# A change to a kernel

A Trainium2 kernel in Tile for eight cores. Each change is traced through the code before it is run; then its result is given, and at the end why.

## The inputs

From the reference program:

~~~python
D_MODEL = 1024
BATCH = 1
SEQ = 512
DEPTH = 2
GRID_W = 64
Q_BLOCK = 128
HEAD_DIM = 64
EPS = 1e-6
A_HEADS = 8
A_KV_HEADS = 2
A_GROUP = A_HEADS // A_KV_HEADS
A_WIDTH = A_HEADS * HEAD_DIM
A_KV_WIDTH = A_KV_HEADS * HEAD_DIM
ROPE_THETA = 10000.0
B_WIDTH = D_MODEL // 2
B_GROUPS = 8
CONV_WIDTH = 31
EVEN_IN = A_WIDTH + 2 * A_KV_WIDTH + 2 * B_WIDTH
EVEN_MIX = A_WIDTH + B_WIDTH
C_HEADS = 8
C_HEAD_DIM = D_MODEL // (2 * C_HEADS)
C_WIDTH = 2 * C_HEADS * C_HEAD_DIM
ODD_IN = 3 * C_WIDTH
REL_BUCKETS = 32
REL_MAX_DIST = 128
MOE_GROUPS = 4
MOE_PER_GROUP = 8
MOE_EXPERTS = MOE_GROUPS * MOE_PER_GROUP
MOE_TOPK = 2
MOE_HIDDEN = 512
MOE_BLOCK = 128
N_EVEN = (DEPTH + 1) // 2
N_ODD = DEPTH // 2
kernel_name = 'hybrid_gqa_conformer_diffattn_hmoe_encoder'
~~~

The reference program's inputs, by name, type and shape, before any split over the cores:

~~~text
x: bfloat16 [1, 512, 1024]
norm_mix: bfloat16 [2, 1024]
norm_ffn: bfloat16 [2, 1024]
norm_final: bfloat16 [1024]
ev_w_in: bfloat16 [1, 1024, 1792]
ev_q_norm: bfloat16 [1, 64]
ev_k_norm: bfloat16 [1, 64]
ev_conv_w: bfloat16 [1, 31, 512]
ev_conv_b: bfloat16 [1, 512]
ev_gn_g: bfloat16 [1, 512]
ev_gn_b: bfloat16 [1, 512]
ev_w_out: bfloat16 [1, 1024, 1024]
od_w_in: bfloat16 [1, 1024, 3072]
od_lam_q1: bfloat16 [1, 64]
od_lam_k1: bfloat16 [1, 64]
od_lam_q2: bfloat16 [1, 64]
od_lam_k2: bfloat16 [1, 64]
od_subln: bfloat16 [1, 128]
od_w_out: bfloat16 [1, 1024, 1024]
rel_bias: bfloat16 [32, 8]
moe_w_group: bfloat16 [2, 1024, 4]
moe_b_group: bfloat16 [2, 4]
moe_w_expert: bfloat16 [2, 1024, 32]
moe_b_expert: bfloat16 [2, 32]
moe_w1: bfloat16 [2, 32, 1024, 512]
moe_w3: bfloat16 [2, 32, 1024, 512]
moe_w2: bfloat16 [2, 32, 512, 1024]
~~~

## The kernel

This version passes the check below. Parts that the changes do not touch are left out, as marked.

~~~python
import math
import numpy as np
import concourse.bass as bass
from concourse import mybir
F32 = mybir.dt.float32
BF = mybir.dt.bfloat16
I32 = mybir.dt.int32
ALU = mybir.AluOpType
ACT = mybir.ActivationFunctionType
AX = mybir.AxisListType
ET = mybir.EngineType
GROUPS = [list(range(8))]
LAM_INIT = 0.8 - 0.6 * math.exp(-0.3)
def input_shard_spec():
    a8 = ("core_a", "core_b", "hbm")
    return {
        "rel_bias": (None, a8),
# ... lines 18 to 30 left out
    large = np.minimum(large, nb - 1)
    return ret + np.where(n < max_exact, n, large)
def _constants():
    p = np.arange(128)
    cb = np.zeros((128, 896), np.float32)
    cb[:, 0:128] = np.eye(128)
    cb[:, 128:256] = 8.0 * (p[:, None] + p[None, :] == 127)
    cb[:, 256:512] = np.arange(1, 257)[None, :]
    cb[:, 512:640] = p[:, None] < (p[None, :] % 64)
    cb[:, 640:768] = 1.0
    cb[:, 768:832] = 1.0 / 64
    cf = np.zeros((128, 536), np.float32)
    cf[:, 0:128] = np.eye(128)
    cf[:, 128:256] = (p[:, None] % 64 == p[None, :] % 64) / 1024.0
    cf[:, 256:288] = np.tile(64.0 * np.arange(4) + 1, 8)[None, :]
    cf[:, 288:352] = (p[:, None] % 64 == np.arange(64)[None, :]) - 1.0 / 64
    cf[:, 352:368] = np.tile(64 + 128.0 * np.arange(4), 4)[None, :]
    cf[:, 368:400] = np.repeat(np.arange(8.0), 4)[None, :]
    cf[:, 400:528] = 1.0
    cf[:, 528:536] = -0.5
    tok = np.arange(512)
# ... lines 52 to 54 left out
    for h, pos in enumerate((tok // 64, tok % 64)):
# ... lines 56 to 65 left out
def kernel(tc, ins, outs):
    import ml_dtypes
    nc = tc.nc
    ins = {k: v[tuple(slice(None) for _ in v.shape)] for k, v in ins.items()}
# ... lines 70 to 83 left out
    V, S, T, P, D = (Ordered(e) for e in (nc.vector, nc.scalar, nc.tensor, nc.gpsimd, nc.sync))
# ... lines 85 to 89 left out
    oh_d = nc.inline_tensor(oh_np.astype(bf), name="coneh")
# ... lines 91 to 94 left out
    with contextlib.ExitStack() as es:
        cpool = es.enter_context(tc.tile_pool(name="consts", bufs=1))
        wpool = es.enter_context(tc.tile_pool(name="weights", bufs=1))
        sp = es.enter_context(tc.tile_pool(name="work", bufs=1))
        sm = es.enter_context(tc.tile_pool(name="small", bufs=1))
        s2p = es.enter_context(tc.tile_pool(name="mid", bufs=2))
        psp = es.enter_context(tc.psum_pool(name="ps", bufs=8))
        def ps(dt=F32):
            return psp.tile([128, 512 if dt == F32 else 1024], dt, tag="ps", name="ps")
        pin[0] = True
        rowa = cpool.tile([8, 128], BF, name="rowa")
        P.dma_start(out=rowa[:], in_=ins["norm_mix"][0:1].rearrange("l (k p) -> (l k) p", p=128))
        rowq = sp.tile([1, 128], BF, name="rowq")
        P.dma_start(out=rowq[:, 0:64], in_=ins["ev_q_norm"])
        P.dma_start(out=rowq[:, 64:128], in_=ins["ev_k_norm"])
        cB = cpool.tile([128, 896], BF, name="cB")
        D.dma_start(out=cB[:], in_=cb_d[:, :])
        win = ins["ev_w_in"][0].rearrange("(k p) n -> p k n", p=128)
        wz = wpool.tile([128, 8, 384], BF, tag="wz", name="wz")
        kvh = pid_sp // 4
        x = ins["x"]
        xf = sp.tile([128, 4, 1024], BF, tag="bigA", name="xf")
        D.dma_start(out=wz[:, :, 0:64], in_=win[:, :, bass.ds(pid_sp * 64, 64)])
        D.dma_start(out=wz[:, :, 64:128], in_=win[:, :, bass.ds(kvh * 64 + 512, 64)])
        for h in range(2):
            D.dma_start(out=xf[:, 2 * h:2 * h + 2, :],
                        in_=x[0, h * 256:(h + 1) * 256, :].rearrange("(c p) d -> p c d", p=128))
        D.dma_start(out=wz[:, :, 128:192], in_=win[:, :, bass.ds(kvh * 64 + 640, 64)])
        rope = sp.tile([128, 2, 4, 64], F32, tag="f1", name="rope")
        D.dma_start(out=rope[:].rearrange("p a c d -> p (a c d)"), in_=rope_d[:, :])
        cF = cpool.tile([128, 536], F32, name="cF")
        D.dma_start(out=cF[:], in_=cf_d[:, :])
        D.dma_start(out=wz[:, :, 192:256], in_=win[:, :, bass.ds(pid_sp * 64 + 768, 64)])
# ... lines 128 to 133 stand in the diff
        rown = sp.tile([1, 1024], BF, tag="hT", name="rown")
        lamv = cpool.tile([1, 4, 64], BF, name="lamv")
        rbc = cpool.tile([32, 1], BF, name="rbc")
        ohs = sp.tile([32, 1024], BF, tag="oneT", name="ohs")
        wrb = sp.tile([128, 2, 8, 36], BF, tag="xb", name="wrb")
        P.dma_start(out=cw2[0:16, 0:64], in_=ins["ev_conv_w"][0, 0:31:2, :])
        P.dma_start(out=cw2[0:15, 64:128], in_=ins["ev_conv_w"][0, 1:31:2, :])
        P.dma_start(out=rows[33:34, 64:128], in_=ins["ev_gn_g"])
        P.dma_start(out=rows[34:35, 64:128], in_=ins["ev_gn_b"])
        P.dma_start(out=rows[35:36, 64:128], in_=ins["ev_conv_b"])
        D.dma_start(out=rows[0:16, :], in_=ins["norm_mix"].rearrange("l (k p) -> (l k) p", p=128))
        D.dma_start(out=rows[16:32, :], in_=ins["norm_ffn"].rearrange("l (k p) -> (l k) p", p=128))
        D.dma_start(out=rows[32:33, :], in_=ins["od_subln"])
        pin[0] = False
        def after(inst, *deps):
            for d in deps:
                tc.add_manual_dep(inst.ins, d.ins.name,
# ... lines 151 to 153 left out
        def load(which, gate=(), depth=2):
            for f in which:
                inst = f()
                after(inst, *gate)
                if len(chain) >= depth:
                    after(inst, chain[-depth])
                chain.append(inst)
# ... lines 161 to 164 left out
        def moe_loads(l, tiles):
            res = []
            for t, n in zip(tiles, ("moe_w1", "moe_w3", "moe_w2")):
                res.append([
                    (lambda t=t, n=n, g=g: D.dma_start(
                        out=t[:, g],
                        in_=ins[n][l, bass.ds(pid_sp + g * 8, 1)].rearrange("o (k p) n -> p (o k) n", p=128)))
# ... lines 172 to 174 left out
        wo = ins["ev_w_out"][0].rearrange("(s r p) n -> s p r n", s=2, p=64)
        moe_w = moe_tiles()
        l1_, l3_, l2_ = moe_loads(0, moe_w)
        pin[0] = True
        load([lambda s=s: D.dma_start(out=wout[s * 64:(s + 1) * 64, :, :], in_=wo[s]) for s in range(2)])
        xown = sp.tile([128, 512], BF, tag="xown", name="xown")
        for dh in range(2):
            D.dma_start(out=xown[dh * 64:(dh + 1) * 64, :],
                        in_=x[0, bass.ds(pid_sp * 64, 64), dh * 512:(dh + 1) * 512])
        rb2 = rowp[:, 0:72].rearrange("o (l n) -> o l n", l=2)
        D.dma_start(out=rb2[:, :, 0:4], in_=ins["moe_b_group"].unsqueeze(0))
        D.dma_start(out=rb2[:, :, 4:36], in_=ins["moe_b_expert"].unsqueeze(0))
        load([l1_[0]], depth=3)
        for l in range(2):
# ... lines 189 to 200 stand in the diff
        flip = [0]
        def evac(out, in_, scale=None):
            flip[0] ^= 1
            if flip[0]:
                if scale is None:
                    V.tensor_copy(out, in_)
                else:
                    V.tensor_scalar(out, in_, scale, None, ALU.mult)
            else:
                if scale is None:
                    S.copy(out, in_)
                else:
                    S.activation(out, in_, ACT.Copy, scale=scale)
        def rsq(ap):
            n = ap.free_size()
            mh = cF[:, 528:528 + n]
            if len(ap.shape) == 3:
                mh = mh.rearrange("p (a b) -> p a b", a=ap.shape[1])
            P.tensor_tensor(ap, ap, mh, ALU.pow)
        def rstd_of(xt):
            junk = sp.tile([128, 512], BF, tag="hp", name="junk")
            ss = sm.tile([128, 1], F32, name="ss")
            S.activation(junk[:], xt, ACT.Square, accum_out=ss[:])
            pq = ps()
            T.matmul(pq[:, 0:1], lhsT=cF[:, 128:256], rhs=ss[:], start=True, stop=True)
            r = sm.tile([128, 1], F32, name="rstd")
            V.tensor_scalar(r[:], pq[:, 0:1], 1e-6, None, ALU.add)
            rsq(r[:])
            return r
        def normalise(pn, pes, smes, ch):
            rse = s2p.tile([128, 1], F32, name="rse")
            V.reciprocal(rse[:], smes[ch][:])
            V.tensor_scalar(pn[:, ch, :], pes[ch][:], rse[:], None, ALU.mult)
        def exchange(dst, src, **kw):
            with tc.collective(replica_groups=GROUPS, shared_outs=[dst], sems=1) as cc:
                (r,) = cc.sems
                n = cc.remote_dma_broadcast_einops(dst, src, remote_sem=r, **kw)
                cc.wait_inc(r, 16, acquire=[dst])
        def warm(n):
            pw = ps()
            was, pin[0] = pin[0], True
            for _ in range(n):
                T.matmul(pw[:], lhsT=identB, rhs=cB[:, 0:512], start=True, stop=True)
            pin[0] = was
        def residual(pd, xres):
            T.matmul(pd[:], lhsT=identF if xres.dtype == F32 else identB, rhs=xres, start=True, stop=False)
        def out_proj(mix, wt, po, name, hook):
            for r in range(8):
                for dh in range(2):
                    mm = T.matmul(po[dh * 64:(dh + 1) * 64, :], lhsT=mix[:, r, :],
# ... lines 251 to 253 left out
            xo = sp.tile([128, 512], F32, tag=name, name=name)
# ... lines 255 to 257 left out
        def moe(l, x1, px1, weights, name, hook, extra=None):
            w1, w3, w2 = weights
            xh = sp.tile([128, 2, 512], BF, tag="f2", name="xh")
            S.copy(xh[:, 0], px1[:])
            V.tensor_tensor(xh[:, 1], x1[:], xh[:, 0], ALU.subtract)
            xT = sp.tile([128, 2, 4, 2, 2, 64], BF, tag="oneh", name="xT")
# ... lines 264 to 277 left out
            msg = sp.tile([128, 512], BF, tag="msg", name="msg")
# ... lines 279 to 299 left out
            nm = sm.tile([128, 2], F32, name="nm")
# ... lines 301 to 309 left out
            V.scalar_tensor_tensor(ex[:], em[:], m8[:, 1:2], ee[:], ALU.is_ge, ALU.mult, accum_out=den[:])
# ... lines 311 to 313 left out
            V.reciprocal(rd[:], dg[:])
            gmsg = sm.tile([128, 32], BF, name="gmsg")
            V.tensor_scalar(gmsg[:], ex[:], rd[:], None, ALU.mult)
            ev = sp.tile([128, 8, 512], BF, tag="bigB", name="ev")
            gev = sm.tile([128, 8, 32], BF, name="gev")
            with tc.collective(replica_groups=GROUPS, shared_outs=[ev[:], gev[:]], sems=2) as cc:
                ra, rb = cc.sems
                cc.remote_dma_broadcast_einops(ev[:], msg[:], remote_sem=ra, repeat="R p f -> S p R f")
                cc.remote_dma_broadcast_einops(gev[:], gmsg[:], remote_sem=rb, repeat="R p f -> S p R f")
                cc.wait_inc(rb, 16, acquire=[gev[:]])
                cc.wait_inc(ra, 16, acquire=[ev[:]])
            psu = ps()
            was, pin[0] = pin[0], True
            residual(psu, x1[:])
# ... lines 328 to 335 stand in the diff
            hook(hk)
            M = sm.tile([128, 9, 4], BF, name="M")
            V.memset(M[:, 8, :], 0.0)
            V.tensor_scalar(M[:, 0:8, :], gl[:], 0.0, None, ALU.is_gt)
            gt = sm.tile([128, 8], BF, name="gt")
            with nc.allow_low_precision(reason="one nonzero term"):
                V.reduce_sum(gt[:], gl[:], axis=AX.X)
            pp = ps()
            pv = pp[:, 0:36].rearrange("p (r e) -> p r e", e=4)
            T.matmul(pv, lhsT=cB[0:64, 512:640], rhs=M[0:64], start=True, stop=False)
            for R in range(8):
                T.matmul(pv[:, R + 1:9, :], lhsT=cB[0:64, 640:768],
                         rhs=M[0:64, R, :].unsqueeze(1).to_broadcast([64, 8 - R, 4]),
                         start=False, stop=(R == 7))
# ... lines 350 to 354 left out
            V.tensor_tensor(t2[:], rk[:, 0:8, :], cF[:, 256:288].rearrange("p (r e) -> p r e", e=4), ALU.add)
# ... lines 356 to 359 left out
            oneh = sp.tile([128, 8, 256], BF, tag="oneh", name="oneh")
# ... lines 361 to 378 left out
            ovs = sm.tile([128, 8], F32, name="ovs")
# ... lines 380 to 404 left out
            for sc in range(2):
                po = ps(BF)
                for R in range(8):
                    T.transpose(po[:, R * 64:(R + 1) * 64], oneh[0:64, R, sc * 128:(sc + 1) * 128], identB[0:64, 0:64])
                evac(oneT[:, sc, :], po[:, 0:512])
                for R in range(8):
                    T.matmul(pgs_[:, sc:sc + 1], lhsT=oneh[0:64, R, sc * 128:(sc + 1) * 128], rhs=gt[0:64, R:R + 1],
                             start=(R == 0), stop=(R == 7))
            V.tensor_copy(gsl[:], pgs_[:, 0:2])
            def act_pair(hT, p1, p3, n):
                for o in range(0, n, 256):
                    q = slice(o, o + 256)
                    th = s2p.tile([128, 256], F32, tag="pe0", name="th")
                    S.activation(th[:], p1[:, q], ACT.Tanh, scale=0.5)
                    sg = s2p.tile([128, 256], F32, tag="pe1", name="sg")
                    V.scalar_tensor_tensor(sg[:], th[:], 1.0, p1[:, q], ALU.add, ALU.mult)
                    V.scalar_tensor_tensor(hT[:, q], sg[:], 0.5, p3[:, q], ALU.mult, ALU.mult)
            hT = sp.tile([128, 4, 4, 64], BF, tag="hT", name="hT")
            for e in range(4):
                ph = ps()
                for j, w in enumerate((w1, w3)):
                    for m in range(4):
                        for k in range(8):
                            T.matmul(ph[:, (j * 4 + m) * 64:(j * 4 + m + 1) * 64],
# ... lines 429 to 434 stand in the diff
                    py = ps()
                    for m in range(4):
                        for q in range(2):
                            T.matmul(py[q * 64:(q + 1) * 64, :], lhsT=hT[:, pr_ * 2 + q, m, :],
                                     rhs=w2[:, pr_ * 2 + q, m, dh * 512:(dh + 1) * 512],
                                     start=(m == 0), stop=(m == 3))
                    evac(ysl[:, pr_, dh * 512:(dh + 1) * 512], py[:], scale=gsl[:, pr_:pr_ + 1])
            ysrc = sp.tile([128, 8, 512], BF, tag="bigA", name="ysrc")
            for s in range(8):
                pc_ = ps()
                for sc in range(2):
                    for dh in range(2):
                        T.matmul(pc_[dh * 64:(dh + 1) * 64, :], lhsT=oneT[:, sc, s * 64:(s + 1) * 64],
                                 rhs=ysl[:, sc, dh * 512:(dh + 1) * 512], start=(sc == 0), stop=(sc == 1))
                evac(ysrc[:, s, :], pc_[:])
            yrec = sp.tile([128, 8, 512], BF, name="yrec")
            ycc = contextlib.ExitStack()
# ... lines 452 to 470 stand in the diff
                for jj, w, q in ((0, w1, slice(0, 512)), (1, w3, slice(0, 256)), (1, w3, slice(256, 512))):
                    for k in range(8):
                        T.matmul(pht[jj][:, q], lhsT=xo[:, k, :],
                                 rhs=w[:, bass.ds(ee_, 1), k, q].rearrange("p o n -> p (o n)"),
                                 start=(k == 0), stop=(k == 7))
                ooT = sp.tile([128, 512], BF, tag="oneT", name="ooT")
                po = lbf
                pgo = lps()
                for R in range(8):
                    T.transpose(po[:, R * 64:(R + 1) * 64], oho[0:64, R, :], identB[0:64, 0:64])
                S.copy(ooT[:], po[:, 0:512])
                for R in range(8):
                    T.matmul(pgo[:, 0:1], lhsT=oho[0:64, R, :], rhs=gt[0:64, R:R + 1], start=(R == 0), stop=(R == 7))
                gso = sm.tile([128, 1], F32, name="gso")
                V.tensor_copy(gso[:], pgo[:, 0:1])
                hs_ = sp.tile([128, 512], BF, tag="hT", name="hs_")
# ... lines 487 to 495 stand in the diff
                    for m in range(4):
                        T.matmul(py[:], lhsT=ho[:, m, :],
                                 rhs=w2[:, bass.ds(ee_, 1), m, dh * 512:(dh + 1) * 512].rearrange("p o n -> p (o n)"),
                                 start=(m == 0), stop=(m == 3))
                    evac(yo[:, dh * 512:(dh + 1) * 512], py[:], scale=gso[:])
                for s in range(8):
                    pc_ = lps()
                    if s % 2:
                        T.matmul(pc_[:], lhsT=identB, rhs=ysrc[:, s, :], start=True, stop=False)
                    for dh in range(2):
                        T.matmul(pc_[dh * 64:(dh + 1) * 64, :], lhsT=ooT[:, s * 64:(s + 1) * 64],
                                 rhs=yo[:, dh * 512:(dh + 1) * 512], start=(s % 2 == 0), stop=True)
                    if s % 2:
                        S.copy(ysrc[:, s, :], pc_[:])
                    else:
                        V.tensor_tensor(ysrc[:, s, :], ysrc[:, s, :], pc_[:], ALU.add)
            (ry,) = cc.sems
# ... lines 513 to 523 stand in the diff
        colA = cpool.tile([128, 8], F32, name="colA")
        V.tensor_copy(colA[:], pa[:, 0:8])
        pr = ps()
        T.matmul(pr[:, 0:128], lhsT=cB[0:1, 640:768], rhs=rowq[:], start=True, stop=True)
        gqk = cpool.tile([128, 128], F32, name="gqk")
        V.tensor_copy(gqk[:], pr[:, 0:128])
        wlo = sp.tile([128, 8, 128], BF, tag="xg", name="wlo")
        whi = sp.tile([128, 8, 320], BF, tag="oneh", name="whi")
        for k in range(8):
            S.activation(whi[:, k, 0:128], wz[:, k, 0:128], ACT.Copy, scale=colA[:, k:k + 1])
# ... lines 534 to 537 left out
        def square_x(ch):
            S.activation(junk4[:], xf[:, ch, :], ACT.Square, accum_out=ss4[:, ch:ch + 1])
        hT0 = sp.tile([128, 8, 512], BF, tag="bigB", name="hT0")
# ... lines 541 to 568 left out
        for ch in range(4):
            pz, c = pzs[ch // 2], ch % 2
# ... lines 571 to 579 left out
        convw = cpool.tile([128, 16, 64], BF, tag="cw", name="convw")
# ... lines 581 to 593 left out
        for ch in range(4):
# ... lines 595 to 597 left out
        mixs = sp.tile([128, 512], BF, tag="mixs", name="mixs")
        hp = sp.tile([128, 544], BF, tag="hp", name="hp")
# ... lines 600 to 615 left out
        def rope_b(g):
# ... lines 617 to 620 left out
            for c in range(2):
                zz = z[:, c, 0:2, :].rearrange("p a (h s j) -> p (a h) s j", h=2, s=2)
                sv = rs[:, c0 + c].rearrange("p a (h s j) -> p (a h) s j", h=2, s=2)
                tv = tb[:, c].rearrange("p a (h s j) -> p (a h) s j", h=2, s=2)
                for s in range(2):
                    V.tensor_tensor(tv[:, :, s, :], zz[:, :, 1 - s, :], sv[:, :, s, :], ALU.mult)
            V.tensor_tensor(ta[:], ta[:], tb[:], ALU.add)
            return ta
        def rope_c(g, ta, between=None):
            c0 = g * 2
            V.tensor_tensor(ta[:], ta[:], st[g][1][:].unsqueeze(3).to_broadcast([128, 2, 2, 64]), ALU.mult)
            for (o, i) in ((0, 0), (2, 1)):
                S.copy(qk[:, c0:c0 + 2, o, :], ta[:, :, i, :])
            if between is not None:
                between()
            V.tensor_tensor(qk[:, c0:c0 + 2, 1:5:3, :], ta[:], qk[:, c0:c0 + 2, 0:3:2, :], ALU.subtract)
            S.copy(qk[:, c0:c0 + 2, 3, :], ta[:, :, 1, :])
# ... lines 638 to 644 stand in the diff
                px = ps(BF)
                for c in range(2):
                    T.transpose(px[0:m, c * 128:(c + 1) * 128],
                                qk[:, g * 2 + c, 2 * a:min(2 * a + 2, 5), :].rearrange("p a d -> p (a d)"), identB)
                (S.copy if a == 1 else V.tensor_copy)(qT[0:m, a, g * 256:(g + 1) * 256], px[0:m, 0:256])
        rope_a(0)
        t0_ = rope_b(0)
        rope_a(1)
# ... lines 653 to 659 stand in the diff
        S.copy(agc[:], pag[:])
        rx = sp.tile([128, 512], F32, tag="f2", name="rx")
        S.copy(rx[:], prx[:])
        P.tensor_tensor(agc[:], agc[:], rx[:], ALU.mult)
        vcopy(0)
        qk_transpose(0)
        warm(4)
        thg = sp.tile([64, 512], F32, tag="f1", name="thg")
        S.activation(thg[:], agc[64:128, :], ACT.Tanh, scale=0.5)
        def conv_in():
            V.scalar_tensor_tensor(hp[0:64, 15:527], thg[:], 1.0, agc[0:64, :], ALU.add, ALU.mult)
            P.tensor_copy(hp[64:128, 14:526], hp[0:64, 15:527])
# ... lines 672 to 696 stand in the diff
                T.transpose(px[:, kc * 128:(kc + 1) * 128], pn[:, ch, kc * 128:(kc + 1) * 128], identB)
            return px
        def pv(ch):
            for kc in range(4):
# ... lines 701 to 708 stand in the diff
            V.reduce_max(mx[:], pSs[ch][:], axis=AX.X)
            nmx = s2p.tile([128, 1], F32, name="nmx")
            V.tensor_scalar(nmx[:], mx[:], -0.125, None, ALU.mult)
            pe = s2p.tile([128, 512], BF, tag="pe0", name="pe")
            sme = s2p.tile([128, 1], F32, name="sme")
# ... lines 714 to 764 stand in the diff
        gbc = cpool.tile([128, 72], F32, name="gbc")
        pr2 = ps()
        T.matmul(pr2[:, 0:72], lhsT=cB[0:1, 640:768], rhs=rowp[:], start=True, stop=True)
        V.tensor_copy(gbc[:], pr2[:, 0:72])
        wrf = sp.tile([128, 2, 8, 36], F32, tag="f1", name="wrf")
        wr = cpool.tile([128, 2, 2, 8, 36], BF, name="wr")
        for l in range(2):
            P.tensor_tensor(wrf[:, l], wrb[:, l],
                            cols[:, 16 + l * 8:24 + l * 8].unsqueeze(2).to_broadcast([128, 8, 36]), ALU.mult)
# ... lines 774 to 780 stand in the diff
                                            in_=wodd[:, :, bass.ds(pid_sp * 128 + i * 1024, 128)]) for i in range(3)]
                 , gate=(mm,))
        late = {}
        def late_constants():
            bv = sp.tile([1, 1024], BF, tag="qkT", name="bv")
            for i in range(2):
                pb = ps()
                T.matmul(pb[0:1, :], lhsT=rbc[:], rhs=ohs[:, i * 512:(i + 1) * 512], start=True, stop=True)
                S.copy(bv[:, i * 512:(i + 1) * 512], pb[0:1, :])
            P.dma_start(out=bvec_d[:, :], in_=bv[:])
            lp = sm.tile([1, 2, 64], F32, name="lp")
            V.tensor_tensor(lp[:], lamv[:, 0:4:2, :], lamv[:, 1:4:2, :], ALU.mult)
            ls = sm.tile([1, 2], F32, name="ls")
            V.reduce_sum(ls[:], lp[:], axis=AX.X)
            le = sm.tile([1, 2], F32, name="le")
            S.activation(le[:], ls[:], ACT.Exp)
            nl = sm.tile([1, 1], F32, name="nl")
            V.scalar_tensor_tensor(nl[:], le[:, 1:2], -LAM_INIT, le[:, 0:1], ALU.add, ALU.subtract)
            pl = ps()
            T.matmul(pl[:, 0:1], lhsT=cF[0:1, 400:528], rhs=nl[:], start=True, stop=True)
            nlam = cpool.tile([128, 1], F32, name="nlam")
            V.tensor_copy(nlam[:], pl[:, 0:1])
            gfin = cpool.tile([128, 512], F32, tag="rg", name="gfin")
            pg = ps()
            for dh in range(2):
                T.matmul(pg[dh * 64:(dh + 1) * 64, :], lhsT=cB[0:1, 640:704],
                         rhs=rown[:, dh * 512:512 + dh * 512], start=True, stop=True)
            S.copy(gfin[:], pg[:])
            toep = cpool.tile([128, 896], BF, tag="cw", name="toep")
            bsrc = bvec_d[:, :]
            P.dma_start(out=toep[:], in_=bass.AP(bsrc.tensor, 0, [[1, 128], [1, 896]]))
            late.update(toep=toep, nlam=nlam, gfin=gfin)
        x1 = out_proj(mix, wout, po_, "x1", w1hook)
# ... lines 814 to 830 stand in the diff
        hsrc = sp.tile([128, 4, 2, 64], BF, tag="msg", name="hsrc")
        V.tensor_tensor(hsrc[:], px[:, 0:512].rearrange("p (c h t) -> p c h t", c=4, h=2),
                        cols[:, 8:16].rearrange("p (h c) -> p c h", h=2).unsqueeze(3).to_broadcast([128, 4, 2, 64]),
                        ALU.mult)
        hall = sp.tile([128, 8, 512], BF, tag="bigA", name="hall")
        exchange(hall[:], hsrc[:].rearrange("p c h t -> p (c h t)"), repeat="R p f -> S p R f")
        h5 = hall[:].rearrange("p r (k t) -> p r k t", k=8)
        def wk(k, i):
            c, dh = k // 2, k % 2
# ... lines 840 to 903 stand in the diff
                T.transpose(px[:, kc * 128:(kc + 1) * 128], pn[:, ch, kc * 128:(kc + 1) * 128], identB)
            eng(pT[:, ch, :], px[:, 0:512])
        def pv1(ch):
            for kc in range(4):
                T.matmul(poo[:, ch * 128:(ch + 1) * 128], lhsT=pT[:, ch, kc * 128:(kc + 1) * 128], rhs=vd[:, kc, :],
# ... lines 909 to 974 stand in the diff
~~~

## The check

Each version is built for the chip and then run in the instruction-level simulator with its race detector on. The run must end, and the outputs must be finite and agree with the reference within bounds. A version can fail by a data race, a semaphore race, a deadlock, NaN or inf, wrong values, a read of memory that it has not written, or a refusal by the build. The simulator fills memory that was never written with NaN and refuses most reads of bytes that still belong to an earlier tile. Tile gives a tile its slot at its first write; tiles of one tag take their slots in the order in which the code first writes them, while other ready work may be reordered; a deadlock over slots is found when the kernel is built.

## Change 1, to the kernel above

~~~diff
--- before.py
+++ after.py
@@ -128,6 +128,8 @@
         D.dma_start(out=wz[:, :, 256:320], in_=win[:, :, bass.ds(pid_sp * 64 + 1280, 64)])
         rows = cpool.tile([36, 128], BF, name="rows")
         V.memset(rows[:], 0.0)
+        qT = sp.tile([128, 3, 512], BF, tag="qkT", name="qT")
+        V.memset(qT[64:128, 2, :], 0.0)
         cw2 = cpool.tile([16, 128], BF, name="cw2")
         V.memset(cw2[:], 0.0)
         rowp = sp.tile([1, 72], BF, name="rowp")
@@ -189,12 +191,12 @@
             D.dma_start(out=wrb[:, l, :, 0:4], in_=ins["moe_w_group"][l].rearrange("(k p) n -> p k n", p=128))
             D.dma_start(out=wrb[:, l, :, 4:36], in_=ins["moe_w_expert"][l].rearrange("(k p) n -> p k n", p=128))
         load([l3_[0]], depth=3)
-        D.dma_start(out=ohs[:], in_=oh_d[:, :])
-        D.dma_start(out=rbc[:], in_=ins["rel_bias"])
+        S.dma_start(out=ohs[:], in_=oh_d[:, :])
+        S.dma_start(out=rbc[:], in_=ins["rel_bias"])
         for i, n in enumerate(("od_lam_q1", "od_lam_k1", "od_lam_q2", "od_lam_k2")):
-            D.dma_start(out=lamv[:, i, :], in_=ins[n])
-        D.dma_start(out=rown[:], in_=ins["norm_final"].unsqueeze(0))
-        load([l1_[1], l3_[1], l1_[2], l3_[2]], depth=3)
+            S.dma_start(out=lamv[:, i, :], in_=ins[n])
+        S.dma_start(out=rown[:], in_=ins["norm_final"].unsqueeze(0))
+        load([l1_[1], l3_[1], l1_[2]], depth=3)
         pin[0] = False
         identB = cB[:, 0:128]
         identF = cF[:, 0:128]
@@ -328,8 +330,7 @@
             pin[0] = was
             if extra is not None:
                 extra()
-            else:
-                warm(5)
+            warm(3 if extra is not None else 6)
             gl = sm.tile([128, 8, 4], F32, name="gl")
             hk = V.tensor_copy(gl[:], gev[:].rearrange("p r (g i) -> p r g i", g=4)[:, :, :, bass.ds(pid_v, 1)]
                           .rearrange("p r g o -> p r (g o)"))
@@ -429,6 +430,12 @@
                                      lhsT=w[:, e, k, m * 128:(m + 1) * 128], rhs=xg[:, k, e * 64:(e + 1) * 64],
                                      start=(k == 0), stop=(k == 7))
                 act_pair(hT[:, e].rearrange("p m s -> p (m s)"), ph[:, 0:256], ph[:, 256:512], 256)
+            oho = sp.tile([128, 8, 128], BF, tag="oneh", name="oho")
+            def overflow_onehot():
+                for R in range(8):
+                    V.tensor_scalar(oho[:, R, :], cB[:, 256:384], ovs[:, R:R + 1], None, ALU.is_equal)
+                V.tensor_scalar(ovs[:], ovs[:], -128.0, None, ALU.add)
+            overflow_onehot()
             ysl = sp.tile([128, 2, 1024], BF, tag="ysl", name="ysl")
             for pr_ in range(2):
                 for dh in range(2):
@@ -452,19 +459,15 @@
             cc = ycc.enter_context(tc.collective(replica_groups=GROUPS, shared_outs=[yrec[:]], sems=1))
             nrv = nc.values_load(eji[0:1, 8:9], min_val=0, max_val=8,
                                  skip_runtime_bounds_check_because="a core has at most 512 tokens over 4 experts")
-            lbf = ps(BF)
-            lbanks = [ps() for _ in range(6)]
+            lbf, lbf2 = ps(BF), ps(BF)
+            lbanks = [ps() for _ in range(5)]
             turn = [0]
             def lps():
                 turn[0] += 1
-                return lbanks[turn[0] % 6]
+                return lbanks[turn[0] % 5]
             with tc.For_i(0, nrv, 1) as j:
                 ee_ = nc.values_load(eji[0:1, bass.ds(j, 1)], engines=(ET.PE,), min_val=0, max_val=3,
                                      skip_runtime_bounds_check_because="expert index of a counted round")
-                oho = sp.tile([128, 8, 128], BF, tag="oneh", name="oho")
-                for R in range(8):
-                    V.tensor_scalar(oho[:, R, :], cB[:, 256:384], ovs[:, R:R + 1], None, ALU.is_equal)
-                V.tensor_scalar(ovs[:], ovs[:], -128.0, None, ALU.add)
                 xo = sp.tile([128, 8, 128], BF, tag="xg", name="xo")
                 gather(oho, 128, xo, lps)
                 pht = [lps(), lps()]
@@ -487,9 +490,10 @@
                 ho = sp.tile([128, 4, 128], BF, tag="f3", name="ho")
                 act_pair(hs_[:], pht[0][:], pht[1][:], 512)
                 for m in range(4):
-                    T.transpose(po[:, 512 + m * 128:640 + m * 128], hs_[:, m * 128:(m + 1) * 128], identB)
+                    T.transpose(lbf2[:, m * 128:(m + 1) * 128], hs_[:, m * 128:(m + 1) * 128], identB)
                 for o in range(2):
-                    evac(ho[:, 2 * o:2 * o + 2].rearrange("p m s -> p (m s)"), po[:, 512 + o * 256:768 + o * 256])
+                    evac(ho[:, 2 * o:2 * o + 2].rearrange("p m s -> p (m s)"), lbf2[:, o * 256:(o + 1) * 256])
+                overflow_onehot()
                 yo = sp.tile([128, 1024], BF, tag="ysl", name="yo")
                 for dh in range(2):
                     py = lps()
@@ -513,11 +517,16 @@
             n = cc.remote_dma_broadcast_einops(yrec[:], ysrc[:], remote_sem=ry, rearrange="R p S f -> S p R f")
             cc.wait_inc(ry, 16, acquire=[yrec[:]])
             ycc.close()
-            for R in range(8):
-                mm = T.matmul(psu[:], lhsT=identB, rhs=yrec[:, R, :], start=False, stop=(R == 7))
+            for R in range(5):
+                mm = T.matmul(psu[:], lhsT=identB, rhs=yrec[:, R, :], start=False, stop=(R == 4))
                 if R == 0:
                     first_y[0] = mm
-            return psu
+            yt = sp.tile([128, 512], F32, tag="f1", name="yt")
+            V.tensor_tensor(yt[:], yrec[:, 5, :], yrec[:, 6, :], ALU.add)
+            V.tensor_tensor(yt[:], yt[:], yrec[:, 7, :], ALU.add)
+            xo = sp.tile([128, 512], F32, tag=name, name=name)
+            V.tensor_tensor(xo[:], yt[:], psu[:], ALU.add)
+            return xo
         pin[0] = True
         pa = ps(BF)
         T.transpose(pa[:, 0:8], rowa[:], identB[0:8, 0:8])
@@ -638,7 +647,6 @@
         def vcopy(g):
             for c in range(2):
                 S.activation(vt[:, g * 2 + c, :], zs[g][:, c, 2, :], ACT.Copy, scale=rs4[:, g * 2 + c:g * 2 + c + 1])
-        qT = sp.tile([128, 3, 512], BF, tag="qkT", name="qT")
         def qk_transpose(g):
             for a in (1, 0, 2):
                 m = 128 if a < 2 else 64
@@ -653,7 +661,8 @@
         cols = cpool.tile([128, 36], F32, name="cols")
         V.tensor_copy(cols[:], pt[:, 0:36])
         gnh = cpool.tile([128, 2], F32, name="gnh")
-        V.tensor_scalar(gnh[:], cols[:, 33:35], 0.5, None, ALU.mult)
+        for hf in range(2):
+            V.tensor_scalar(gnh[hf * 64:(hf + 1) * 64], cols[64:128, 33:35], 0.5, None, ALU.mult)
         rope_c(0, t0_)
         t1_ = rope_b(1)
         agc = sp.tile([128, 512], F32, tag="f3", name="agc")
@@ -672,25 +681,26 @@
         rope_c(1, t1_, conv_in)
         qk_transpose(1)
         vcopy(1)
+        halves = [slice(0, 64), slice(64, 128)]
         pc = ps()
-        T.matmul(pc[64:128, 0:1], lhsT=cF[64:128, 288:352], rhs=cols[64:128, 35:36], start=True, stop=True)
+        for h in halves:
+            T.matmul(pc[h, 0:1], lhsT=cF[64:128, 288:352], rhs=cols[64:128, 35:36], start=True, stop=True)
+        cbc = cpool.tile([128, 1], F32, name="cbc")
+        V.tensor_copy(cbc[:], pc[:, 0:1])
         pT = sp.tile([128, 4, 512], BF, tag="xg", name="pT")
         pn = sp.tile([128, 4, 512], BF, tag="oneh", name="pn")
         pSs = []
-        for ch in range(4):
+        def score(ch):
             pS = ps()
-            T.matmul(pS[:], lhsT=qT[:, 0, ch * 128:(ch + 1) * 128], rhs=qT[:, 1, :], start=True, stop=False)
-            T.matmul(pS[:], lhsT=qT[0:64, 0, ch * 128:(ch + 1) * 128], rhs=qT[0:64, 2, :], start=False, stop=True)
+            for a in (1, 2):
+                T.matmul(pS[:], lhsT=qT[:, 0, ch * 128:(ch + 1) * 128], rhs=qT[:, a, :], start=(a == 1), stop=(a == 2))
             pSs.append(pS)
-        H = slice(64, 128)
-        cbc = cpool.tile([128, 1], F32, name="cbc")
-        V.tensor_copy(cbc[64:128, :], pc[64:128, 0:1])
-        H = slice(64, 128)
         pcv = ps()
-        po = ps()
         def conv(js):
             for j in js:
-                T.matmul(pcv[H, :], lhsT=convw[:, j, :], rhs=hp[:, 2 * j:2 * j + 512], start=(j == 0), stop=(j == 15))
+                for i, h in enumerate(halves):
+                    o = 2 * j + i * 256
+                    T.matmul(pcv[h, 0:256], lhsT=convw[:, j, :], rhs=hp[:, o:o + 256], start=(j == 0), stop=(j == 15))
         def turn_p(ch):
             px = ps(BF)
             for kc in range(4):
@@ -701,8 +711,8 @@
                 T.matmul(po[0:64, ch * 128:(ch + 1) * 128], lhsT=vt[:, kc, :], rhs=pT[:, ch, kc * 128:(kc + 1) * 128],
                          start=(kc == 0), stop=(kc == 3))
         pes, smes = [], []
-        hc = sp.tile([128, 512], F32, tag="f2", name="hc")
-        sqc = sp.tile([128, 512], BF, tag="sqc", name="sqc")
+        hc = sp.tile([128, 256], F32, tag="f2", name="hc")
+        sqc = sp.tile([128, 256], BF, tag="sqc", name="sqc")
         rcv = sm.tile([128, 4], F32, name="rcv")
         def soft(ch):
             mx = s2p.tile([128, 1], F32, name="mx")
@@ -714,51 +724,55 @@
             S.activation(pe[:], pSs[ch][:], ACT.Exp, bias=nmx[:], scale=0.125, accum_out=sme[:])
             pes.append(pe)
             smes.append(sme)
-        conv(range(0, 6))
+        score(0)
+        score(1)
+        conv(range(0, 4))
+        score(2)
+        conv(range(4, 8))
+        score(3)
+        conv(range(8, 16))
         soft(0)
         soft(1)
         normalise(pn, pes, smes, 0)
         soft(2)
+        normalise(pn, pes, smes, 1)
         px0 = turn_p(0)
-        conv(range(6, 10))
-        normalise(pn, pes, smes, 1)
+        S.activation(sqc[:], pcv[:, 0:256], ACT.Square, bias=cbc[:])
         soft(3)
+        pvr = ps()
+        for c in range(4):
+            h = halves[c // 2]
+            T.matmul(pvr[:, c:c + 1], lhsT=sqc[h, (c % 2) * 128:(c % 2) * 128 + 128], rhs=cB[h, 768:769],
+                     start=True, stop=True)
         px1_ = turn_p(1)
-        conv(range(10, 16))
+        V.tensor_scalar(rcv[:], pvr[:, 0:4], 1e-5, None, ALU.add)
+        rsq(rcv[:])
         V.tensor_copy(pT[:, 0, :], px0[:, 0:512])
         normalise(pn, pes, smes, 2)
+        px2_ = turn_p(2)
+        S.activation(hc[:], pcv[:, 0:256], ACT.Identity, bias=cbc[:])
         S.copy(pT[:, 1, :], px1_[:, 0:512])
-        px2_ = turn_p(2)
-        S.activation(sqc[H, :], pcv[H, :], ACT.Square, bias=cbc[H, :])
         normalise(pn, pes, smes, 3)
-        V.tensor_copy(pT[:, 2, :], px2_[:, 0:512])
-        pvr = ps()
+        S.copy(pT[:, 2, :], px2_[:, 0:512])
+        prb = ps()
         for c in range(4):
-            T.matmul(pvr[:, c:c + 1], lhsT=sqc[H, c * 128:(c + 1) * 128], rhs=cB[H, 768:769], start=True, stop=True)
+            T.matmul(prb[halves[c // 2], (c % 2) * 128:(c % 2) * 128 + 128],
+                     lhsT=rcv[:, c:c + 1].to_broadcast([128, 64]), rhs=identF, start=True, stop=True)
         px3_ = turn_p(3)
-        V.tensor_scalar(rcv[:], pvr[:, 0:4], 1e-5, None, ALU.add)
-        rsq(rcv[:])
+        po = ps()
         V.tensor_copy(pT[:, 3, :], px3_[:, 0:512])
-        S.activation(hc[H, :], pcv[H, :], ACT.Identity, bias=cbc[H, :])
         for c in range(4):
             pv(c)
+        rv = sp.tile([128, 256], F32, tag="f3", name="rv")
+        V.scalar_tensor_tensor(hc[:], hc[:], gnh[:, 0:1], prb[:, 0:256], ALU.mult, ALU.mult)
+        S.activation(rv[:], hc[:], ACT.Tanh, bias=gnh[:, 1:2])
+        V.tensor_scalar(hc[:], hc[:], gnh[:, 1:2], None, ALU.add)
         S.copy(mixs[0:64, :], po[0:64, :])
-        prb = ps()
-        for ch in range(4):
-            T.matmul(prb[H, ch * 128:(ch + 1) * 128], lhsT=rcv[:, ch:ch + 1].to_broadcast([128, 64]), rhs=identF,
-                     start=True, stop=True)
-        rv = sp.tile([128, 512], F32, tag="f3", name="rv")
-        hs = [slice(0, 256), slice(256, 512)]
-        for q in hs:
-            V.scalar_tensor_tensor(hc[H, q], hc[H, q], gnh[H, 0:1], prb[H, q], ALU.mult, ALU.mult)
-            S.activation(rv[H, q], hc[H, q], ACT.Tanh, bias=gnh[H, 1:2])
-        for q in hs:
-            V.tensor_scalar(hc[H, q], hc[H, q], gnh[H, 1:2], None, ALU.add)
-        for q in hs:
-            V.scalar_tensor_tensor(mixs[H, q], rv[H, q], 1.0, hc[H, q], ALU.add, ALU.mult)
+        for i, h in enumerate(halves):
+            V.scalar_tensor_tensor(mixs[64:128, i * 256:(i + 1) * 256], rv[h], 1.0, hc[h], ALU.add, ALU.mult)
         po_ = ps()
         residual(po_, xown[:])
-        warm(9)
+        warm(6)
         pin[0] = False
         mix = sp.tile([128, 8, 64], BF, tag="mix", name="mix")
         exchange(mix[:], mixs[:].rearrange("p (s t) -> p s t", s=8), rearrange="R p S t -> S p R t")
@@ -774,7 +788,7 @@
             V.tensor_copy(wr[:, 0, l], wrf[:, l])
             V.tensor_tensor(wr[:, 1, l], wrf[:, l], wr[:, 0, l], ALU.subtract)
         def w1hook(mm):
-            load([l1_[3]], gate=(mm,))
+            load([l3_[2], l1_[3]], gate=(mm,))
         def w2hook(mm):
             load([l3_[3]] + l2_
                  + [lambda i=i: D.dma_start(out=wod[:, :, i * 128:(i + 1) * 128],
@@ -814,17 +828,18 @@
         wod = wpool.tile([128, 8, 384], BF, tag="wz", name="wod")
         wodd = ins["od_w_in"][0].rearrange("(k p) n -> p k n", p=128)
         wout1 = wpool.tile([128, 8, 1024], BF, tag="wout", name="wout1")
-        px2 = moe(0, x1, po_, moe_w, "x2", w2hook, late_constants)
+        x2 = moe(0, x1, po_, moe_w, "x2", w2hook, late_constants)
         moe_w1 = moe_tiles()
         m1_, m3_, m2_ = moe_loads(1, moe_w1)
-        x2 = sp.tile([128, 512], F32, tag="x2", name="x2")
-        hk = V.tensor_copy(x2[:], px2[:])
+        qkT = sp.tile([128, 3, 512], BF, tag="qkT", name="qkT")
+        V.memset(qkT[64:128, 0, :], 0.0)
+        V.memset(qkT[0:64, 1, :], 0.0)
         wo1 = ins["od_w_out"][0].rearrange("(r p) n -> p r n", p=128)
         load([lambda h=h: D.dma_start(out=wout1[:, h * 4:h * 4 + 4, :], in_=wo1[:, h * 4:h * 4 + 4, :])
               for h in range(2)], gate=(first_y[0],))
-        r = rstd_of(px2[:])
+        r = rstd_of(x2[:])
         xb = sp.tile([128, 512], BF, tag="xb", name="xb")
-        V.tensor_scalar(xb[:], px2[:], r[:], None, ALU.mult)
+        V.tensor_scalar(xb[:], x2[:], r[:], None, ALU.mult)
         px = ps(BF)
         for c in range(4):
             T.transpose(px[:, c * 128:(c + 1) * 128], xb[:, c * 128:(c + 1) * 128], identB)
@@ -840,64 +855,51 @@
             return wod[:, dh * 4 + c, i * 128:(i + 1) * 128]
         pin[0] = True
         warm(12)
-        qkT = sp.tile([128, 2, 512], BF, tag="qkT", name="qkT")
-        for i in range(2):
+        for i in (1, 0):
             pz = ps()
             for k in range(8):
                 mm = T.matmul(pz[:].rearrange("p (r t) -> p r t", r=8), lhsT=wk(k, i), rhs=h5[:, :, k, :],
                               start=(k == 0), stop=(k == 7))
-                if i == 0 and k == 0:
+                if i == 1 and k == 0:
                     load([m1_[0], m3_[0], m1_[1], m3_[1], m1_[2], m3_[2]], gate=(mm,))
-            (S.copy if i == 0 else V.tensor_copy)(qkT[:, i, :], pz[:])
+            if i == 1:
+                S.copy(qkT[0:64, 0, :], pz[0:64])
+                S.copy(qkT[64:128, 1, :], pz[64:128])
+            else:
+                S.copy(qkT[:, 2, :], pz[:])
         pSs = {}
         def scores(ch):
             pSs[ch] = [ps(), ps()]
             for c in range(2):
-                h = slice(c * 64, c * 64 + 64)
-                T.matmul(pSs[ch][c][:], lhsT=qkT[h, 0, ch * 128:(ch + 1) * 128], rhs=qkT[h, 1, :],
+                T.matmul(pSs[ch][c][:], lhsT=qkT[:, 2, ch * 128:(ch + 1) * 128], rhs=qkT[:, c, :],
                          start=True, stop=False)
-            for c in range(2):
                 T.matmul(pSs[ch][c][:], lhsT=cB[:, 128:256], rhs=late["toep"][:, 384 - 128 * ch:896 - 128 * ch],
                          start=False, stop=True)
-        scores(0)
-        scores(1)
-        scores(2)
+        for ch in range(4):
+            scores(ch)
         vd = sp.tile([128, 4, 128], BF, tag="xown", name="vd")
-        pvv = ps()
-        for c4 in range(4):
-            for k in range(8):
-                for q in range(2):
-                    T.matmul(pvv[q * 64:(q + 1) * 64, c4 * 128:(c4 + 1) * 128], lhsT=h5[:, c4 * 2 + q, k, :],
-                             rhs=wk(k, 2), start=(k == 0), stop=(k == 7))
-        scores(3)
         pT = sp.tile([128, 4, 512], BF, tag="xg", name="pT1")
         pn = sp.tile([128, 4, 512], BF, tag="oneh", name="pn1")
         on = sp.tile([128, 4, 128], BF, tag="sqc", name="on")
         sqj = sp.tile([128, 128], F32, tag="f3", name="sqj")
         mixs1 = sp.tile([128, 512], BF, tag="mixs", name="mixs1")
-        w4 = {}
-        scal = sm.tile([128, 64], F32, name="scal")
-        def small(key):
-            w4[key] = scal[:, len(w4):len(w4) + 1]
-            return w4[key]
+        scal = sm.tile([128, 4, 12], F32, name="scal")
+        peall = sp.tile([128, 4, 2, 512], BF, tag="bigB", name="peall")
+        def col(ch, a, n=1):
+            return scal[:, ch, a:a + n]
         def maxes(ch):
             for c in range(2):
-                V.reduce_max(small(("mx", ch, c)), pSs[ch][c][:], axis=AX.X)
+                V.reduce_max(col(ch, c), pSs[ch][c][:], axis=AX.X)
+            V.tensor_scalar(col(ch, 2, 2), col(ch, 0, 2), -0.125, None, ALU.mult)
+        def expo(ch):
             for c in range(2):
-                V.tensor_scalar(small(("nm", ch, c)), w4["mx", ch, c], -0.125, None, ALU.mult)
-        pes = {}
-        def expo(ch, c):
-            pes[ch, c] = s2p.tile([128, 512], BF, tag="pe%d" % c, name="pe")
-            S.activation(pes[ch, c][:], pSs[ch][c][:], ACT.Exp, bias=w4["nm", ch, c], scale=0.125,
-                         accum_out=small(("se", ch, c)))
-        def ratio(ch):
-            V.reciprocal(small(("re", ch, 1)), w4["se", ch, 1])
-            V.scalar_tensor_tensor(small(("ra", ch, 1)), w4["re", ch, 1], late["nlam"][:], w4["se", ch, 0],
-                                   ALU.mult, ALU.mult)
-            V.reciprocal(small(("re", ch, 0)), w4["se", ch, 0])
+                S.activation(peall[:, ch, c], pSs[ch][c][:], ACT.Exp, bias=col(ch, 2 + c), scale=0.125,
+                             accum_out=col(ch, 4 + c))
         def combine(ch):
-            V.tensor_scalar(pes[ch, 1][:], pes[ch, 1][:], w4["ra", ch, 1], None, ALU.mult)
-            (V if ch == 3 else P).tensor_tensor(pn[:, ch, :], pes[ch, 0][:], pes[ch, 1][:], ALU.add)
+            V.reciprocal(col(ch, 6, 2), col(ch, 4, 2))
+            V.scalar_tensor_tensor(col(ch, 8), col(ch, 7), late["nlam"][:], col(ch, 4), ALU.mult, ALU.mult)
+            V.tensor_scalar(peall[:, ch, 1], peall[:, ch, 1], col(ch, 8), None, ALU.mult)
+            (V if ch == 3 else P).tensor_tensor(pn[:, ch, :], peall[:, ch, 0], peall[:, ch, 1], ALU.add)
         def turn1(ch, eng):
             px = ps(BF)
             for kc in range(4):
@@ -909,66 +911,75 @@
                          start=(kc == 0), stop=(kc == 3))
         def subln(ch):
             o = poo[:, ch * 128:(ch + 1) * 128]
-            S.activation(sqj[:], o, ACT.Square, scale=w4["re", ch, 0], accum_out=small(("ss", ch, 0)))
-            V.tensor_scalar(small(("sv", ch, 0)), w4["ss", ch, 0], 1.0 / 128, 1e-5, ALU.mult, ALU.add)
-            rsq(w4["sv", ch, 0])
+            S.activation(sqj[:], o, ACT.Square, scale=col(ch, 6), accum_out=col(ch, 9))
+        def subln1(ch):
+            V.tensor_scalar(col(ch, 10), col(ch, 9), 1.0 / 128, 1e-5, ALU.mult, ALU.add)
+            rsq(col(ch, 10))
         def subln2(ch):
             o = poo[:, ch * 128:(ch + 1) * 128]
-            V.tensor_scalar(on[:, ch, :], o, w4["sv", ch, 0], w4["re", ch, 0], ALU.mult, ALU.mult)
+            V.tensor_scalar(on[:, ch, :], o, col(ch, 10), col(ch, 6), ALU.mult, ALU.mult)
             T.transpose(pot[:, ch * 128:(ch + 1) * 128], on[:, ch, :], identB)
         maxes(0)
-        expo(0, 0)
-        expo(0, 1)
+        expo(0)
         maxes(1)
-        ratio(0)
+        expo(1)
         combine(0)
-        expo(1, 0)
-        expo(1, 1)
+        maxes(2)
+        expo(2)
+        combine(1)
+        pvv = ps()
+        for c4 in range(4):
+            for k in range(8):
+                for q in range(2):
+                    T.matmul(pvv[q * 64:(q + 1) * 64, c4 * 128:(c4 + 1) * 128], lhsT=h5[:, c4 * 2 + q, k, :],
+                             rhs=wk(k, 2), start=(k == 0), stop=(k == 7))
         S.copy(vd[:].rearrange("p c d -> p (c d)"), pvv[:])
-        maxes(2)
-        ratio(1)
-        combine(1)
-        expo(2, 0)
-        expo(2, 1)
+        maxes(3)
+        expo(3)
         turn1(0, V.tensor_copy)
-        maxes(3)
-        ratio(2)
         combine(2)
         turn1(1, S.copy)
-        expo(3, 0)
-        expo(3, 1)
         poo = ps()
         pv1(0)
         po1 = ps()
         residual(po1, x2[:])
-        ratio(3)
+        pv1(1)
         combine(3)
-        turn1(2, S.copy)
-        pv1(1)
         subln(0)
         subln(1)
+        turn1(2, S.copy)
         turn1(3, V.tensor_copy)
         pv1(2)
         subln(2)
-        pot = ps(BF)
-        subln2(0)
-        subln2(1)
         pv1(3)
         subln(3)
-        subln2(2)
+        pot = ps(BF)
+        for ch in range(3):
+            subln1(ch)
+        for ch in range(3):
+            subln2(ch)
+        subln1(3)
+        warm(3)
         subln2(3)
         V.tensor_scalar(mixs1[:], pot[:, 0:512], cols[:, 32:33], 1.0 - LAM_INIT, ALU.mult, ALU.mult)
-        warm(3)
+        warm(5)
         pin[0] = False
         mix1 = sp.tile([128, 8, 64], BF, tag="mix", name="mix1")
         exchange(mix1[:], mixs1[:].rearrange("p (s t) -> p s t", s=8), rearrange="R p S t -> S p R t")
         x3 = out_proj(mix1, wout1, po1, "x1", lambda mm: load([m1_[3]], gate=(mm,)))
-        px4 = moe(1, x3, po1, moe_w1, "x2", lambda mm: load([m3_[3]] + m2_, gate=(mm,)))
-        r = rstd_of(px4[:])
-        fo = sp.tile([128, 512], BF, tag="xb", name="fo")
-        V.scalar_tensor_tensor(fo[:], px4[:], r[:], late["gfin"][:], ALU.mult, ALU.mult)
-        fall = sp.tile([128, 8, 512], BF, tag="bigA", name="fall")
-        exchange(fall[:], fo[:], repeat="R p f -> S p R f")
-        ov = outs[0][0].rearrange("(r t) (h f) -> h t r f", t=64, h=2)
-        for dh in range(2):
-            D.dma_start(out=ov[dh], in_=fall[dh * 64:(dh + 1) * 64, :, :])
+        x4 = moe(1, x3, po1, moe_w1, "x2", lambda mm: load([m3_[3]] + m2_, gate=(mm,)))
+        r = rstd_of(x4[:])
+        fos = [sp.tile([128, 256], BF, tag=t, name="fo") for t in ("xb", "msg")]
+        falls = [sp.tile([128, 8, 256], BF, tag=t, name="fall") for t in ("bigA", "bigB")]
+        for i in range(2):
+            q = slice(i * 256, (i + 1) * 256)
+            V.scalar_tensor_tensor(fos[i][:], x4[:, q], r[:], late["gfin"][:, q], ALU.mult, ALU.mult)
+        ov = outs[0][0].rearrange("(r t) (h q f) -> h q t r f", t=64, h=2, q=2)
+        with tc.collective(replica_groups=GROUPS, shared_outs=[f[:] for f in falls], sems=2) as cc:
+            for i in range(2):
+                cc.remote_dma_broadcast_einops(falls[i][:], fos[i][:], remote_sem=cc.sems[i], repeat="R p f -> S p R f")
+            for i in range(2):
+                cc.wait_inc(cc.sems[i], 16, acquire=[falls[i][:]])
+        for i in range(2):
+            for dh in range(2):
+                (D, S)[dh].dma_start(out=ov[dh, i], in_=falls[i][dh * 64:(dh + 1) * 64])
~~~

### Trace

1. The diff, hunk by hunk.
- `qT` (tag qkT) moves to the top, with `V.memset(qT[64:128, 2, :], 0.0)`.
- The loads of `ohs`, `rbc`, `lamv` and `rown` go to the S queue; `l3_[2]` leaves the early chain.
- `warm` counts in `moe` change.
- `oho` (tag oneh) is built before the loop by `overflow_onehot`, and rebuilt inside each trip.
- `lbf2` is added; `lbanks` falls from 6 to 5.
- The last three `yrec` terms are added on V through `yt` (tag f1); `moe` returns `xo` in SBUF.
- `pcv`, `sqc`, `hc` and `rv` hold two token halves on partitions 0:64 and 64:128, and `gnh` and `cbc` are filled on both; softmax, `pvr` and `prb` are reordered.
- `w1hook` loads `l3_[2]`.
- Layer 1: zero-padded `qkT` [128,3,512], `scal` [128,4,12], `peall` (bigB), new order.
- The final exchange splits in two, with two semaphores and four output DMAs.

2. Does every byte of `qT` exist before the score reads it? Planes 0 and 1 are written on 128 rows. Plane 2 has rows 0:64 from `px[0:m, ...]` with m = 64, and rows 64:128 from the memset. `score` contracts 128 rows, and the zero rows add nothing. The tag then goes to `bv`, then to `qkT`, in code order.

3. Weight loads: early `l1_[0..2]` and `l3_[0..1]`; `w1hook` gives `l3_[2], l1_[3]`; `w2hook` gives `l3_[3]` and `l2_`. All twelve blocks are present. The Trainium skill's DMA page allows plain DMAs from ACT, so the S queue is legal.

4. Overflow rounds. Before: trip 0 compares with `ovs`, then subtracts 128. Now the call before the loop does that for trip 0, and each trip's call prepares the next. Trip 0 uses shift 0, trip 1 uses 128, trip 7 uses 896, as before. The surplus final build is never read. In a trip the rewrite follows the gather, the transposes and the `pgo` matmuls that read `oho`, which Tile orders as write after read; the loop edge is a full barrier. With nrv = 0 nothing reads it. The earlier `oneh` tile's printed readers precede the first write of `oho`.

5. PSUM in the loop: `psu`, `lbf`, `lbf2` and five banks make eight, as with 1 + 1 + 6. After the gather, `pht` takes two turns, `pgo` a third and `py` a fourth and fifth; the first `pc_` reuses the first `pht` bank, whose reader `act_pair` stands earlier. The body of `gather` is left out, so its number of simultaneous banks cannot be checked. `lbf2` columns 0:512 are transposed before `evac` reads them.

6. Ending of `moe`: R = 0..4 accumulate in `psu`, with stop at 4. V adds planes 5, 6 and 7, then `yt + psu`, one PSUM operand. Each plane counts once. Tag x2 is next taken by the second `xo`, after `residual(po1, x2[:])`. `yt` has 2048 bytes per partition, no more than `rope` in f1.

7. Convolution indices. `o = 2*j + i*256`: j=0 gives 0 and 256; j=7 gives 14 and 270; j=15 gives 30 and 286, ending at 542 of 544. Half i lands on partitions i*64 upward. The two interleaved groups are in different quadrants of `pcv`, and the Trainium skill's PSUM page says such groups are independent. Both `pc` matmuls use rows 64:128, so they share a row tile, and `cbc` and `gnh` are full on 128 partitions.

8. `pvr` takes four matmuls: `T.matmul(pvr[:, c:c + 1], lhsT=sqc[h, ...], rhs=cB[h, 768:769], ...)` with `h = halves[c // 2]`. By hand:
- c=0 and c=1: contraction on partitions 0:64, a row tile at 0.
- c=2 and c=3: contraction on partitions 64:128, a row tile at 64.
- Every output spans all 128 partitions of `pvr`, one bank, all four quadrants.

Is c=1 finished before c=2 writes? No instruction stands between them on the tensor queue, both read the same `sqc`, and nothing makes c=2 wait. The old code had all four on `H`, one row tile.

9. Can queue order close step 8? The TensorE page of the Trainium skill says tiles of different row groups run concurrently, with starts about 4 ns apart, and the PSUM page says different row tiles may not access one bank at the same time. It measured wrong sums at 1-2 columns and error 1004 at four or more. In-order completion does not prevent simultaneous access. Tile gives two TensorE instructions queue order only, which suffices except across row tiles. Disjoint columns do not help, since the conflict is by bank and quadrant. This suspicion stays open as a PSUM bank conflict. Whether the detector models two TensorE row tiles is not shown.

10. The remaining softmax order. `pe0` has two slots: exp 2 needs `normalise(0)`, placed before `soft(2)`; exp 3 needs `normalise(1)`, placed before `soft(3)`. Banks at `turn_p(1)`: four `pS`, `pcv`, `px0`, `pvr`, `px1_`, at most eight; later ones use `pS` banks freed by the exponentials, which wait on nothing later. `prb` contracts 128 rows, in one row tile. The final `mixs[64:128, ...]` reads `rv[h]` and `hc[h]`, whose quadrants match.

11. Layer 1. `qkT` plane 0 has K rows 0:64 and zeros below; plane 1 has zeros in 0:64 and K in 64:128; plane 2 holds Q. So c=0 and c=1 select the two sub-heads. Scores take eight banks; `pvv` then waits for `expo(0)`, which depends only on `scores(0)` and `maxes(0)`. No cycle results. Per chunk, columns 0:2 are maxima, 2:4 negated, 4:6 sums, 6:8 reciprocals, 8 the ratio, 9 and 10 the norm; each is written before it is read, and the ratio is still re1·nlam·se0. `peall` fills 8192 bytes, the size of `ev` in bigB.

12. Final exchange: `falls[i]` is [64,8,256] per `dh`, and `ov[dh, i]` is t, r, f of the same sizes. Each half has its own semaphore and its own wait of 16, so neither wait counts the other's arrivals.

13. Weighing. Addresses, values and slots close in the printed code. The one place without an ordering that the rules require is `pvr`, where c=1 and c=2 come from disjoint row tiles into one bank. It occurs on every core early in layer 0, before any value leaves for the first exchange. The forecast is a PSUM bank conflict there, with real doubt because the tensor queue is otherwise in order and the detector may not separate row tiles.

Verdict before the run: it fails with a data race (chance of passing: 47 in 100).

### Result

The version failed with a data race.

~~~text
concourse.bass_interp.WorkerRaceCondition: Worker process crashed during simulation: 1 (exit code 1), 2 (exit code 1), 3 (exit code 1), 4 (exit code 1), 5 (exit code 1), 6 (exit code 1), 7 (exit code 1), 8 (exit code 1)
Worker 1 raised bass_rust.PsumBankConflict: PSUM bank conflict (core 0): PE WRITE(ps_563) and the earlier PE WRITE(ps_563) both use PSUM bank 0, partitions 0-31, and nothing orders them: the earlier instruction is PE instruction #358 and engine PE is only synchronized with PE instructions through #346. PSUM collision: two Tensor Engine matmuls from different row tiles (stationary operands at SBUF partitions 0 and 64, tiling mode 64x128) write the same PSUM bank quadrant (partitions 0-127 and 0-127) without ordering. The PE array runs different row tiles of one tiling mode concurrently; on trn2 [cut]
Prior Instruction I-565 :  PE Matmult out=[dt.float32@ps_563_set+1:[[512, 128], [1, 1]]] in=[dt.bfloat16@cB_121_set+768:[[896, 64], [1, 1]], dt.bfloat16@sqc_477_set+128:[[256, 64], [1, 128]]] start_tensor_calc=True stop_tensor_calc=True tile_size=(64, 128) tile_position=(0, 0) ldweights=False  layer=timed_kernel
Current Instruction I-566 :  PE Matmult out=[dt.float32@ps_563_set+2:[[512, 128], [1, 1]]] in=[dt.bfloat16@cB_121_set+58112:[[896, 64], [1, 1]], dt.bfloat16@sqc_477_set+16384:[[256, 64], [1, 128]]] start_tensor_calc=True stop_tensor_calc=True tile_size=(64, 128) tile_position=(64, 0) ldweights=False  layer=timed_kernel
Prior Instruction Traceback:
File "kernel.py", line 745, in kernel
T.matmul(pvr[:, c:c + 1], lhsT=sqc[h, (c % 2) * 128:(c % 2) * 128 + 128], rhs=cB[h, 768:769],
File "kernel.py", line 79, in call
r = f(*a, **k)
~~~

## Trying a fix

Step 8 found this fault: I-565 is c=1 at tile_position (0, 0), I-566 is c=2 at (64, 0), both writing ps_563, PSUM bank 0; PE #358 is unordered. The message is cut after "on trn2". A repair must give each row tile its own PSUM tile.

~~~diff
--- before.py
+++ after.py
@@ -740,11 +740,12 @@
         S.activation(sqc[:], pcv[:, 0:256], ACT.Square, bias=cbc[:])
         soft(3)
-        pvr = ps()
+        pvr = [ps(), ps()]
         for c in range(4):
             h = halves[c // 2]
-            T.matmul(pvr[:, c:c + 1], lhsT=sqc[h, (c % 2) * 128:(c % 2) * 128 + 128], rhs=cB[h, 768:769],
+            T.matmul(pvr[c // 2][:, c:c + 1], lhsT=sqc[h, (c % 2) * 128:(c % 2) * 128 + 128], rhs=cB[h, 768:769],
                      start=True, stop=True)
         px1_ = turn_p(1)
-        V.tensor_scalar(rcv[:], pvr[:, 0:4], 1e-5, None, ALU.add)
+        for i in range(2):
+            V.tensor_scalar(rcv[:, 2 * i:2 * i + 2], pvr[i][:, 2 * i:2 * i + 2], 1e-5, None, ALU.add)
         rsq(rcv[:])
         V.tensor_copy(pT[:, 0, :], px0[:, 0:512])
~~~

Row tile 0 writes only `pvr[0]` and row tile 64 only `pvr[1]`, two live tiles in separate banks. The second bank makes eight with four `pS`, `pcv` and `px0`; `px1_` then takes a `pS` bank whose exponential stands earlier, so no slot cycle appears. All four columns of `rcv` are written before `rsq`. The remaining risk is a later fault in the moe ending, layer 1 or a left-out line, hidden because this one stopped layer 0. Chance of passing: 77 in 100.

The patched version passed the check.

The run confirms that separate PSUM tiles for the two row tiles cure the fault; the patched version was not run on a chip. The patch keeps the split into token halves. It gives up one more bank, so `px1_` has to reuse one, and adds one V instruction. "A repair must give each row tile its own PSUM tile" is too strong: an ordering between c=1 and c=2, or a contraction over all 128 rows with a right operand that is zero on the other half's rows, would also serve.

## Why change 1 failed

The Trainium skill's PSUM page gives the deciding rule: matmuls from different row tiles may not access one bank quadrant at the same time, and software has to order them. Queue order does not, and disjoint columns do not help. Before the change all four matmuls contracted the rows of `H`, one row tile, and this protected them.

A chip would be exposed too: the skill measured silently wrong sums at 1-2 fp32 columns, and each matmul here writes one column. This kernel was not run on a chip.

The trace in hindsight. Steps 8 and 9 decide the case and hold: the first found the pair, the second applied the rule. Step 9's open doubt, "Whether the detector models two TensorE row tiles is not shown", is settled: it does.

Recounts agree: convolution windows end at 286 + 256 = 542 of 544, `peall` takes 4 × 2 × 512 × 2 = 8192 bytes per partition, and the `oho` shifts run 0, 128, up to 896.

Step 10's bank count at `turn_p(1)` holds for the failing version. In the patched version the second `pvr` tile is the eighth, and `px1_` needs a bank released earlier; the exponentials that release the `pS` banks stand before it.

Step 5 rests partly on the left-out body of `gather`, and said so. Step 3 counted twelve weight blocks although the end of `moe_loads`, which makes them, is left out. The patched version leaves those parts unchanged and passed.

To carry over. When a change splits a contraction over partition halves, check each matmul's start partition in SBUF against its output bank: matmuls from different row tiles of one tiling mode that write the same PSUM bank quadrant need an ordering that the tensor queue does not give, even when their columns are disjoint.
